# A change to a kernel

A Trainium2 kernel in Tile. Each change is traced through the code before it is run; then its result is given, and at the end why.

## The inputs

From the reference program:

~~~python
D_MODEL = 1024
BATCH = 1
SEQ = 128
DEPTH = 2
DEC_BATCH = 1
DEC_SEQ = 1024
PAST_LEN = 128
GRID_W = 64
D_MIX = 2 * D_MODEL
N_MIXERS = 4
D_BRANCH = D_MIX // N_MIXERS
HEAD_DIM = 64
N_HEADS = D_BRANCH // HEAD_DIM
N_DIR = 2
CHUNK = 64
CONV_W = 4
CONV_PAD = ((CONV_W - 1) // 2, CONV_W // 2)
LRU_C = 8.0
LORA_W = 64
LORA_A = 64
ROPE_BASE = 100.0
EPS = 1e-6
P_MLSTM = 5 * D_BRANCH + 4 * N_HEADS
P_LRU = 2 * D_BRANCH
P_RET = 4 * D_BRANCH
RWKV_SHIFT = 3 * D_BRANCH + LORA_W + LORA_A
P_RWKV = RWKV_SHIFT + D_BRANCH
P_IN = P_MLSTM + P_LRU + P_RET + P_RWKV
SPLITS = [P_MLSTM, P_MLSTM + P_LRU, P_MLSTM + P_LRU + P_RET]
kernel_name = 'hybrid_parallel_heads_diffusion_step'
~~~

The reference program's inputs, by name, type and shape:

~~~text
x_prompt: float32 [1, 128, 1024]
x_sample: float32 [1, 1024, 1024]
c: float32 [1, 1024]
state_mlstm_c: float32 [1, 2, 2, 8, 64, 64]
state_mlstm_n: float32 [1, 2, 2, 8, 64]
state_mlstm_m: float32 [1, 2, 2, 8]
state_lru_h: float32 [1, 2, 2, 512]
state_ret_r: float32 [1, 2, 2, 8, 64, 64]
state_rwkv_s: float32 [1, 2, 2, 8, 64, 64]
c_ctx: float32 [1024]
norm_g: float32 [2, 1024]
w_mod: float32 [2, 1024, 3072]
b_mod: float32 [2, 3072]
w_in: float32 [2, 1024, 7840]
w_out: float32 [2, 2048, 1024]
mlstm_gate_b: float32 [2, 32]
lru_conv_w: float32 [2, 4, 512]
lru_conv_b: float32 [2, 512]
lru_gate_w: float32 [2, 2, 2, 8, 64, 64]
lru_gate_b: float32 [2, 2, 2, 512]
lru_lambda: float32 [2, 2, 512]
ret_theta: float32 [2, 2, 8]
rwkv_mu: float32 [2, 1664]
rwkv_w0: float32 [2, 2, 512]
rwkv_w2: float32 [2, 2, 64, 512]
rwkv_a0: float32 [2, 2, 512]
rwkv_a2: float32 [2, 2, 64, 512]
rwkv_kk: float32 [2, 512]
rwkv_ka: float32 [2, 512]
rwkv_rk: float32 [2, 512]
final_g: float32 [1024]
~~~

## The kernel

This version passes the check below. Parts that the changes do not touch are left out, as marked.

~~~python
import numpy as np
from contextlib import ExitStack
import concourse.bass as bass
import concourse.bacc as _bacc
import concourse.tile as _tile
from concourse import mybir
from concourse.bass_utils import run_bass_kernel_spmd
F32 = mybir.dt.float32
F32R = mybir.dt.float32r
ACT = mybir.ActivationFunctionType
ALU = mybir.AluOpType
AXX = mybir.AxisListType.X
PSUM = bass.MemoryType.PSUM
DRAM = bass.MemoryType.DRAM
MUL, ADD, SUB, MAX, MIN = ALU.mult, ALU.add, ALU.subtract, ALU.max, ALU.min
D = 1024
KT = 8
NPT = 128
NST = 1024
T = NPT + NST
CH3 = 384
# ... lines 22 to 25 left out
class B:
# ... lines 27 to 29 left out
        self.st = ExitStack()
        self.anchors = None
    def pool(self, name, bufs=1, space=None, **kw):
        if space is not None:
            kw["space"] = space
        return self.st.enter_context(self.tc.tile_pool(name=name, bufs=bufs, **kw))
    def tt(self, e, out, a, b, op):
        return e.tensor_tensor(out=out, in0=a, in1=b, op=op)
    def stt(self, e, out, a, sc, b, op0, op1):
        assert e is self.v
        return e.scalar_tensor_tensor(out=out, in0=a, scalar=sc, in1=b, op0=op0, op1=op1)
    def ts(self, e, out, a, s1, op0, s2=None, op1=None):
        if s2 is None:
            return e.tensor_scalar(out=out, in0=a, scalar1=s1, scalar2=None, op0=op0)
        return e.tensor_scalar(out=out, in0=a, scalar1=s1, scalar2=s2, op0=op0, op1=op1)
    def act(self, out, a, f, scale=1.0, bias=0.0):
        return self.a.activation(out=out, in_=a, func=f, scale=scale, bias=bias)
    def mm(self, out, l, r, start=True, stop=True):
        i = self.t.matmul(out, l, r, start=start, stop=stop)
        if self.anchors is not None:
            self.anchors.append(i)
        return i
    def dma(self, out, in_):
        return self.s.dma_start(out=out, in_=in_)
# ... lines 54 to 74 left out
    def rw_shift(self, q, u, s, grid):
        mu, omu = self.rc["mu"][:, q:q + 1], self.rdc["omu"][:, q:q + 1]
        self.act(s, u, ACT.Identity, scale=omu)
        if not grid:
            for pp, k in self.parts(q, 832):
                so, ui = (s[pp, 1:], u[pp, :-1]) if k == 0 else (s[pp, :-1], u[pp, 1:])
                self.stt(self.v, so, ui, mu[pp], so, MUL, ADD)
            return
        for pp, k in self.parts(q, 416):
            if k < 2:
                sv, uv = (x[pp].rearrange("p (r w) -> p r w", w=64) for x in (s, u))
                so, ui = (sv[:, :, 1:64], uv[:, :, 0:63]) if k == 0 else (sv[:, :, 0:63], uv[:, :, 1:64])
            else:
                so, ui = (s[pp, 64:], u[pp, :-64]) if k == 2 else (s[pp, :-64], u[pp, 64:])
            self.stt(self.v, so, ui, mu[pp], so, MUL, ADD)
    def pst(self, tag="a"):
        return self.rps.tile([128, 512], F32, tag=tag, name=tag, bufs=2 if tag == "a" else 1)
    def rw_layer(self, l, col):
        self.rc = col
        rl = self.rl
        d = self.rdc = {}
        def newc(n, w):
            d[n] = rl.tile([128, w], F32, name="rwc_" + n)
            return d[n]
        self.ts(self.v, newc("omu", 13), col["mu"], -1.0, MUL, 1.0, ADD)
        self.ts(self.v, newc("w0h", 8), col["w0"], 0.5, MUL)
        self.ts(self.v, newc("a0h", 8), col["a0"], 0.5, MUL)
        self.ts(self.v, newc("ka2", 4), col["ka"], 0.5, MUL)
        self.ts(self.v, newc("ka1", 4), col["ka"], -0.5, MUL, 1.0, ADD)
        self.lw = rl.tile([128, 2, 512], F32, name="lora_w")
        self.dma(self.lw, self.i["rwkv_lora"][l])
        self.lx = rl.tile([128, T], F32, name="lora_x")
        for grid, s in ((False, slice(0, NPT)), (True, slice(NPT, T))):
            u = self.rt.tile([128, NST], F32, tag="ld", name="lu")[:, :s.stop - s.start]
            self.dma(u, self.uc("lwla", 0)[:, s])
            self.rw_shift(12, u, self.lx[:, s], grid)
        self.act(self.lx[0:64], self.lx[0:64], ACT.Tanh)
    def headsum(self, out_fn, src, n):
        for o in range(0, n, 512):
            ps = self.pst()
            self.mm(ps, self.c["bones"], src[:, o:o + 512])
            out_fn(ps, slice(o, o + 512))
    def rw_all(self, l):
        units = [(0, 0), (0, 1), (None, 0)] + [(p, su) for p in (1, 2, 3) for su in range(2)]
        for p in range(4):
            self.yc(3, p)
        P, S = {}, {}
        self.anchors = []
        def prepare(n):
            p, su = units[n]
            S[n] = {"f": self.rw_prep(P[p], "f", 8 * su), "b": self.rw_prep(P[p], "b", 0 if p is None else 8 - 8 * su)}
            for dn in "fb":
                self.rw_scores(dn, S[n][dn])
            with self.tc.high_priority(offset=HP2):
# ... lines 129 to 142 stand in the diff
                prepare(n + 2)
            if n + 1 < len(units):
# ... lines 145 to 151 stand in the diff
        grid = p is not None
        W = NST if grid else 4 * NPT
        segs = [(p, slice(0, NST))] if grid else [(q, slice(NPT * q, NPT * q + NPT)) for q in range(4)]
        src = slice(NPT, T) if grid else slice(0, NPT)
        X = dict(p=p, W=W, segs=segs, src=src)
        ld = lambda tag, name: rt.tile([128, NST], F32, tag=tag, name=name)[:, :W]
        for j, n in enumerate("rkv"):
            u = ld("ld", "u_" + n)
            X[n] = rp.tile([128, NST], F32, tag="s_" + n, name="s_" + n)[:, :W]
            for q, s in segs:
                self.dma(u[:, s], self.uc("rw_" + n, q)[:, src])
                self.rw_shift(4 * j + q, u[:, s], X[n][:, s], grid)
        r, k, v = X["r"], X["k"], X["v"]
        kk = X["kk"] = rp.tile([128, NST], F32, tag="kk", name="kk")[:, :W]
        for q, s in segs:
            self.ts(self.v, kk[:, s], k[:, s], col["kk"][:, q:q + 1], MUL)
        sq = ld("ld", "sq")
        self.act(sq, kk, ACT.Square)
        rn = ld("ld2", "rn")
        self.headsum(lambda ps, s: self.ts(self.v, rn[:, s], ps, 1e-24, MAX), sq, W)
        self.act(rn, rn, ACT.Ln)
        self.act(rn, rn, ACT.Exp, scale=-0.5)
        self.tt(self.g, kk, kk, rn, MUL)
        X["bo"] = self.dr.tile([128, NST], F32, tag="bo", name="bo")[:, :W]
        rk = ld("ld", "rk")
        for q, s in segs:
            self.stt(self.v, rk[:, s], r[:, s], col["rk"][:, q:q + 1], k[:, s], MUL, MUL)
        bs = ld("ld2", "bs")
        self.headsum(lambda ps, s: self.tt(self.v, bs[:, s], ps, v[:, s], MUL), rk, W)
# ... lines 181 to 208 stand in the diff
        di = "fb".index(dn)
        ch = lambda x: x.rearrange("p (c t) -> p c t", t=64)
        rt, rd = self.rt, self.rd
        tl = lambda tag: rt.tile([128, 512], F32, tag=tag, name=tag, bufs=TB)
        if X["p"] is None:
            segs = [(q, s, slice(0, NPT)) for q, s in X["segs"]]
        else:
            segs = [(X["p"], slice(0, 512), slice(NPT + 64 * c0, NPT + 64 * c0 + 512))]
        r, k, kk = (X[n][:, tk] for n in ("r", "k", "kk"))
        tw, ta, bb = tl("tw"), tl("ta"), tl("bb")
        for h, dst, b0 in ((0, tw, d["w0h"]), (1, ta, d["a0h"])):
            ps = self.pst()
            for q, s, x in segs:
                self.mm(ps[:, s], self.lw[HV[h], di, 128 * q:128 * q + 128], self.lx[HV[h], x])
                self.act(dst[:, s], ps[:, s], ACT.Tanh, scale=0.5, bias=b0[:, 4 * di + q:4 * di + q + 1])
        self.ts(self.v, tw, tw, 1.0, ADD)
        if dn == "f":
            self.v.tensor_tensor_scan(out=bb, data0=c["scan64"][:, 0:512], data1=tw, initial=0.0, op0=MUL, op1=ADD)
        else:
            self.v.tensor_tensor_scan(out=bb[:, ::-1], data0=c["scan64"][:, 1:513][:, ::-1], data1=tw[:, ::-1],
                                      initial=0.0, op0=MUL, op1=ADD)
        P = tw
        self.act(P, bb, ACT.Exp, scale=-CE)
        self.act(bb, bb, ACT.Exp, scale=CE)
# ... lines 233 to 237 left out
        AR = rd.tile([128, 8, 2, 64], F32, tag="AR" + dn, name="AR")
# ... lines 239 to 249 left out
        for q, s, _ in segs:
# ... lines 251 to 253 left out
        return dict(c0=c0, PL=PL, AR=AR, BK=BK, t12=t12)
    def rw_scores(self, dn, s):
        SC = s["SC"] = self.rd.tile([128, 8, 2, 128], F32, tag="SC" + dn, name="SC")
# ... lines 257 to 265 left out
    def rw_tokens(self, X, dn, s):
        rd, c0, AR, SC = self.rd, s["c0"], s["AR"], s["SC"]
# ... lines 268 to 276 left out
        ps = self.pst().rearrange("p (g x) -> p g x", x=128)
# ... lines 278 to 281 left out
        ps = self.pst().rearrange("p (g h x) -> p g h x", h=2, x=64)
# ... lines 283 to 296 left out
    def rw_solve(self, S):
        rt, dr, v = self.rt, self.dr, self.v
# ... lines 299 to 325 left out
    def rw_mid(self, S):
        rt = self.rt
        rows = lambda e, q: slice(64 * q + 32 * e, 64 * q + 32 * e + 32)
        cols = lambda e: slice(32 - 32 * e, 64 - 32 * e)
        D = [(e, S[dn], q) for e, dn in enumerate("fb") for q in range(2)]
# ... lines 331 to 334 left out
        ps = bps()
# ... lines 336 to 340 left out
        ps = bps()
# ... lines 342 to 345 left out
        ps = bps()
# ... lines 347 to 352 left out
        for dn in "fb":
            AR, SC, UV = (S[dn][n] for n in ("AR", "SC", "UV"))
# ... lines 355 to 361 left out
        for dn in "fb":
            SC, UV = S[dn]["SC"], S[dn]["UV"]
# ... lines 364 to 372 left out
        p, rd = X["p"], self.rd
        D, pu = {}, {}
# ... lines 375 to 426 left out
        self.act(e, ax, ACT.Exp, scale=-1.0)
# ... lines 428 to 437 left out
    def chain(self, prev, ins):
        if prev is not None:
            self.tc.add_manual_dep(ins.ins, prev.ins.name,
                                   mybir.DependencyInfo(mybir.DependencyClass.NoSync, mybir.DependencyReason.DATA),
                                   reason="bank")
        return ins
    def tok_norm_gate(self, pool, ps, y, p, m, gname, k2, tags, pt_tag):
        c = self.c
        sq = pool.tile([128, 18, 64], F32, tag=tags[0], name="nsq")
        yv = y.rearrange("p i (h d) -> p (i h) d", d=64)
        self.act(sq, yv, ACT.Square)
        ss = pool.tile([128, 18], F32, tag="nss", name="nss")
        self.v.tensor_reduce(out=ss, in_=sq, op=ADD, axis=AXX)
        self.act(ss, ss, ACT.Ln, scale=1.0 / (64 * k2 * k2), bias=c["eps"])
        self.act(ss, ss, ACT.Exp, scale=-0.5)
        self.tt(self.g, yv, yv, ss[:, :, None].broadcast_to([128, 18, 64]), MUL)
        g = pool.tile([128, T], F32, tag=tags[1], name="ng")
        self.dma(g, self.uc(gname, p))
        sg = sq.rearrange("p a d -> p (a d)")
# ... lines 457 to 469 left out
    def ml_layer(self, l):
        c = self.c
        self.load_consts(self.mp, ("mlm_f", "mlm_b"))
        tp = self.mp
# ... lines 474 to 476 left out
        ps = self.xps
        with self.tc.tile_pool(name="ml_gate", bufs=1, side=RIGHT) as gp:
# ... lines 479 to 553 left out
    def ml_pair(self, l, p):
        c = self.c
        H = (slice(0, 64), slice(64, 128))
        mp, ps = self.mq, self.xps
        uq = self.uc("ml_q", p)
        Q = []
# ... lines 560 to 577 left out
        for g in range(0, 9, 3):
            G = slice(g, g + 3)
# ... lines 580 to 582 left out
            kw = mp.tile([128, 3, 2, 2, 64], F32, tag="kw", name="mkw")
# ... lines 584 to 606 left out
            W = mp.tile([128, 2, 3, 128], F32, tag="W", name="mW", bufs=MLB)
# ... lines 608 to 624 left out
            hd = mp.tile([128, 2, 3, 2, 64], F32, tag="kw", name="mhd")
# ... lines 626 to 641 left out
        self.act(o, o, ACT.Tanh, scale=0.5)
# ... lines 643 to 646 left out
        rp = self.tp
# ... lines 648 to 666 left out
    def rt_pair(self, l, p):
        c, dd = self.c, self.rtd
        H = (slice(0, 64), slice(64, 128))
        rp, ps = self.tq, self.xps
        X = {}
        rcos = rp.tile([128, 9, 2, 64], F32, tag="U", name="rcos").rearrange("p i h e -> p (i h e)")[:, :NST]
        rsin = rp.tile([128, 9, 2, 64], F32, tag="R", name="rsin").rearrange("p i h e -> p (i h e)")[:, :NST]
# ... lines 674 to 676 left out
            x = X[n] = rp.tile([128, T], F32, tag=n, name="rt" + n)
# ... lines 678 to 691 left out
        D = rp.tile([128, 2, 128], F32, tag="D", name="rtD")
        E = rp.tile([128, 3, 2, 2, 64], F32, tag="kw", name="rtE")[:, 0].rearrange("p h d e -> p h (d e)")
# ... lines 694 to 703 left out
        QX = []
# ... lines 705 to 711 left out
        R = rp.tile([128, 9, 2, 64], F32, tag="R", name="rtR")
# ... lines 713 to 716 left out
            kw = rp.tile([128, 3, 2, 2, 64], F32, tag="kw", name="rkw")
# ... lines 718 to 739 left out
            sd = rp.tile([128, 2, 3, 128], F32, tag="kw", name="rsd")
# ... lines 741 to 757 left out
    def lr_layer(self, l, col):
# ... lines 759 to 762 left out
        sp = d["sp"] = lp.tile([128, 8], F32, name="lr_sp")
# ... lines 764 to 768 left out
    def lr_pair(self, l, p):
        c, dd = self.c, self.lrd
        col = dd["col"]
        lp, ps = self.lq, self.xps
# ... lines 773 to 776 left out
        W = lambda j: cw[:, 4 * j + p:4 * j + p + 1]
        self.act(xc, xb, ACT.Identity, scale=W(1), bias=col["cb"][:, p:p + 1])
# ... lines 779 to 785 left out
        for d in range(2):
            tr, ti = tl("tr"), tl("ti")
            for gi, dst in ((0, tr), (1, ti)):
                for o in range(0, T, CH3):
                    pt = ps.tile([128, 512], F32, tag="x2", name="lrg")
# ... lines 791 to 815 left out
        sg = tl("tr")
# ... lines 817 to 819 left out
    def open_main(self):
        self.consts()
        self.modp = self.pool("mod")
        self.dr = self.pool("dr1", bufs=2, space=DRAM)
        self.dr0 = self.pool("dr0", space=DRAM)
        self.params()
    def pmain(self):
        return self.mainps.tile([128, 512], F32, tag="main", name="main")
    def params(self):
        p = self.modp
        self.par = {}
        for n in ("ng", "fg", "bmod"):
# ... lines 832 to 834 left out
            self.par[n] = t
        sc = p.tile([128, KT, 2], F32, name="silu_c")
        t = p.tile([128, KT, 2], F32, name="c_in")
        self.dma(t, self.i["cT"])
        self.act(sc, t, ACT.Tanh, scale=0.5)
        self.stt(self.v, sc, sc, 1.0, t, ADD, MUL)
        self.ts(self.v, sc, sc, 0.5, MUL)
        self.sc = sc
        self.mod = [p.tile([128, 24, 2], F32, name="mod%d" % l) for l in range(2)]
    def modulation(self, l, ms, pool, tag="raw", bufs=2):
        for m in ms:
            w = pool.tile([128, KT, 128], F32, tag=tag, name="wmod", bufs=bufs)
            self.dma(w, self.i["w_mod"][l, m])
            ps = self.pmain()
# ... lines 849 to 880 stand in the diff
                if m % 2:
                    self.stt(self.v, hl[:, m, s], xs[:, m, s], sh, hh[:, m, s].bitcast(F32), ADD, SUB)
# ... lines 883 to 888 stand in the diff
    def in_proj(self, l, wp, sp, hh, hl, mods):
        n = 0
        mods = list(mods)
        rh = wp.tile([128, 3, KT, 128], F32R, name="wring_h")
        rl = wp.tile([128, 3, KT, 128], F32R, name="wring_l")
        pos = 0
        for t_, (kind, name, p, tiles) in enumerate(JOBS):
            nt = len(tiles)
            if pos + nt > 3:
                pos = 0
            with self.tc.high_priority(offset=HP2):
                for z, t in enumerate(tiles):
                    raw = wp.tile([128, KT, 128], F32, tag="raw", name="raw", bufs=2)
                    self.dma(raw, self.i["w_in"][l, t])
                    self.split_w(raw, rh[:, pos + z], rl[:, pos + z])
            hi, lo = rh[:, pos:pos + nt], rl[:, pos:pos + nt]
            pos += nt
            if kind == "C":
                dst = self.U[l, name, p] = self.dr0.tile([128, T], F32, name="u_%s_%d_%d" % (name, p, l))
                units = [(dst[:, o:o + CH3], slice(o, o + CH3), CH3) for o in range(0, T, CH3)]
            else:
                dst = self.U[l, name, p] = self.dr0.tile([9, 128, 256], F32, name="ut_%s_%d_%d" % (name, p, l))
                units = [(dst[i], slice(128 * i, 128 * i + 128), 256) for i in range(9)]
            for d, s, w in units:
                ps = self.pmain()
                j = 0
                for k in range(KT):
                    for a, b in ((hi, hh), (hi, hl), (lo, hh)):
                        if kind == "C":
                            x, y = a[:, 0, k], b[:, k, s]
                        else:
                            x, y = b[:, k, s], a[:, :, k]
                        self.mm(ps[:, :w], x, y, start=(j == 0), stop=(j == 3 * KT - 1))
                        j += 1
                with self.tc.high_priority(offset=HP2):
                    q = sp.tile([128, CH3], F32, tag="st", name="st", bufs=3)
                    if n % 2:
                        self.a.copy(q[:, :w], ps[:, :w])
                    else:
                        self.v.tensor_copy(q[:, :w], ps[:, :w])
                    n += 1
                    self.dma(d, q[:, :w])
            if mods and t_ > 8:
# ... lines 932 to 938 stand in the diff
            c = slice(o, o + CH3)
            yh = yp.tile([128, 4, CH3], F32R, tag="yh", name="yh")
            yl = yp.tile([128, 4, CH3], F32R, tag="yl", name="yl")
            for j, k in enumerate(ks):
                raw = yp.tile([128, CH3], F32, tag="yr", name="yr", bufs=1)
                self.dma(raw, self.Y[l, g, k][:, c])
                self.split_w(raw, yh[:, j], yl[:, j])
            for m in range(8):
                raw = wp.tile([128, 4, 128], F32, tag="oraw", name="oraw")
                hi = wp.tile([128, 4, 128], F32R, tag="owh", name="owh")
                lo = wp.tile([128, 4, 128], F32R, tag="owl", name="owl")
                self.dma(raw[:, :nk], self.i["w_out"][l, g, m][:, ks[0]:ks[0] + nk])
                self.split_w(raw[:, :nk], hi[:, :nk], lo[:, :nk])
                if o == 0:
                    X[m] = self.dr0.tile([128, T], F32, name="x_%d_%d_%d_%d" % (l, g, ks[0], m))
                xi = sp.tile([128, CH3], F32, tag="x", name="xi")
                self.dma(xi, self.X[m][:, c])
                ps = self.pmain()
                j = 0
# ... lines 958 to 979 stand in the diff
        self.ones = self.modp.tile([128, 128], F32, name="ones")
        self.v.memset(self.ones, 1.0)
# ... lines 982 to 996 stand in the diff
            def yc(m, p):
# ... lines 998 to 1016 stand in the diff
                    self.mp = Q("mp", **R)
                    self.ml_layer(l)
                    self.mq = Q("mq", **R)
                    for p in range(4):
                        self.ml_pair(l, p)
                    with ExitStack() as st2:
                        Q = lambda n, b=1, **kw: st2.enter_context(tc.tile_pool(name=n + "_%d" % l, bufs=b, **kw))
                        self.lp = Q("lp", **R)
                        self.lr_layer(l, self.load_cols(self.lp, l, ("cw", "cb", "lam", "gb", "h0"), "lr_"))
                        self.lq = Q("lq", **R)
                        for p in range(4):
                            self.lr_pair(l, p)
                    with ExitStack() as st2:
                        Q = lambda n, b=1, **kw: st2.enter_context(tc.tile_pool(name=n + "_%d" % l, bufs=b, **kw))
                        self.tp = Q("tp", **R)
                        self.rt_layer(l)
                        self.tq = Q("tq", **R)
# ... lines 1034 to 1067 stand in the diff
        for n in names:
            a = self.i["p_" + pre + n]
            col[n] = pool.tile([128, a.shape[2]], F32, name="c_" + pre + n)
            self.dma(col[n], a[l])
        return col
HP1 = 1000000
HP2 = 2000000
RIGHT = "right"
RDB = 2
SPREAD = 0.9
MB = 1
MLB = 1
YOB = 1
TB = 1
HV = (slice(0, 64), slice(64, 128))
def jobs():
    r, order = [], []
    t = 0
    def add(kind, name, p, n=1):
        nonlocal t
        r.append((kind, name, p, list(range(t, t + n))))
        t += n
    def ml(p):
# ... lines 1091 to 1097 left out
    def rt(p):
# ... lines 1099 to 1111 left out
def host_consts():
# ... lines 1113 to 1116 left out
    r["c_bones"] = np.kron(np.eye(2), np.ones((64, 64))).astype(np.float32)
# ... lines 1118 to 1128 left out
    r["c_rt_pos"] = np.stack([127 - np.arange(128), np.arange(128)], 1).astype(np.float32)
    tok = np.arange(NST)
    fr = np.float32(100.0) ** (-np.arange(16, dtype=np.float32) / np.float32(16))
    ang = np.concatenate([(tok // 64).astype(np.float32)[:, None] * fr, (tok % 64).astype(np.float32)[:, None] * fr], 1)
    cos, sin = np.cos(ang).T, np.sin(ang).T
    r["c_rcos"] = np.ascontiguousarray(np.tile(cos, (4, 1)))
    r["c_rsin"] = np.ascontiguousarray(np.tile(np.concatenate([-sin, sin], 0), (2, 1)))
    return r
def host(I):
    L = 2
    A = {k: np.asarray(v) for k, v in I.items()}
    r = host_consts()
    cont = np.ascontiguousarray
    x = np.concatenate([A["x_prompt"][0], A["x_sample"][0]], 0)
# ... lines 1143 to 1148 stand in the diff
    r["ng"] = flat(A["norm_g"])
    r["fg"] = flat(A["final_g"][None])
    w = A["w_in"]
    o_lr, o_rt, o_rw = 2592, 2592 + 1024, 2592 + 1024 + 2048
    gt = np.zeros((L, D, 128), np.float32)
    for d, s_ in ((0, 0), (64, 8), (32, 16), (96, 24)):
        gt[:, :, d:d + 8] = w[:, :, 2560 + s_:2560 + s_ + 8]
    src = {"ml_q": 0, "ml_k": 512, "ml_v": 1024, "ml_o": 1536, "ml_g": 2048, "lr_x": o_lr, "lr_g": o_lr + 512,
           "rt_q": o_rt, "rt_k": o_rt + 512, "rt_v": o_rt + 1024, "rt_g": o_rt + 1536,
           "rw_r": o_rw, "rw_k": o_rw + 512, "rw_v": o_rw + 1024, "lwla": o_rw + 1536, "rw_g": o_rw + 1664}
    tiles = []
    for kind, name, p, ts in JOBS:
        if name == "ml_gate":
            tiles.append(gt)
        elif name == "ml_vo":
            for n in ("ml_v", "ml_o"):
                tiles.append(w[:, :, src[n] + 128 * p:src[n] + 128 * p + 128])
        else:
            for j in range(len(ts)):
                o = src[name] + 128 * (p * len(ts) + j)
                tiles.append(w[:, :, o:o + 128])
    wi = np.stack(tiles, 1)
    r["w_in"] = cont(wi.reshape(L, len(tiles), 8, 128, 128).transpose(0, 1, 3, 2, 4))
    r["w_out"] = cont(A["w_out"].reshape(L, 4, 4, 128, 8, 128).transpose(0, 1, 4, 3, 2, 5))
    gb = np.zeros((L, 128, 1), np.float32)
# ... lines 1174 to 1179 stand in the diff
    r["mlstm_cn0"] = pairs(cn)
    r["ret_r0"] = pairs(A["state_ret_r"][0])
    r["ret_theta"] = cont(A["ret_theta"].reshape(L, 1, 16))
    r["rwkv_s0"] = cont(A["state_rwkv_s"][0].reshape(L, 2, 4, 2, 64, 64).transpose(0, 1, 2, 3, 5, 4).reshape(L, 2, 4, 128, 64))
    r["rwkv_lora"] = cont(np.concatenate([A["rwkv_w2"], A["rwkv_a2"]], 2).transpose(0, 2, 1, 3))
    gw = np.zeros((L, 4, 128, 4, 128), np.float32)
    for h in range(8):
        s_ = slice(64 * (h % 2), 64 * (h % 2) + 64)
        gw[:, h // 2, s_, :, s_] = A["lru_gate_w"][:, :, :, h].reshape(L, 4, 64, 64).transpose(0, 2, 1, 3)
    r["lru_gw"] = gw
    for n, k in (("cw", "lru_conv_w"), ("cb", "lru_conv_b"), ("lam", "lru_lambda"), ("gb", "lru_gate_b")):
        r["p_lr_" + n] = cols(A[k].reshape(L, -1))
    r["p_lr_h0"] = cols(A["state_lru_h"][0].reshape(L, -1))
    for n, k in (("mu", "mu"), ("w0", "w0"), ("a0", "a0"), ("kk", "kk"), ("ka", "ka"), ("rk", "rk")):
        r["p_rw_" + n] = cols(A["rwkv_" + k].reshape(L, -1))
    return r
OUTS = {"yT": (8, 128, T), "mlstm_cn": (2, 4, 128, 2, 65), "mlstm_m": (2, 2, 8, 1), "lru_h": (2, 2, 4, 128, 1),
        "ret_r": (2, 4, 128, 2, 64), "rwkv_s": (2, 2, 4, 128, 64)}
def unpack(o):
    cont = np.ascontiguousarray
    y = o["yT"].reshape(D, T).T
    up = lambda a: cont(a.reshape(2, 4, 2, 64, 2, a.shape[-1]).transpose(0, 2, 1, 4, 3, 5).reshape(2, 2, 8, 64, -1))
    cn = up(o["mlstm_cn"])
    sw = o["rwkv_s"].reshape(2, 2, 8, 64, 64).transpose(0, 1, 2, 4, 3)
    return (cont(y[:NPT])[None], cont(y[NPT:])[None], cont(cn[..., :64])[None], cont(cn[..., 64])[None],
            cont(o["mlstm_m"][..., 0])[None], cont(o["lru_h"].reshape(2, 2, 512))[None], up(o["ret_r"])[None],
            cont(sw)[None])
def kernel(**inputs):
# ... lines 1208 to 1210 left out
    ins = {n: nc.dram_tensor("in_" + n, a.shape, dt(a), kind="ExternalInput").ap() for n, a in arrays.items()}
# ... lines 1212 to 1216 left out
~~~

## The check

Each version is built for the chip and then run in the instruction-level simulator with its race detector on. The run must end, and the outputs must be finite and agree with the reference within bounds. A version can fail by a data race, a semaphore race, a deadlock, NaN or inf, wrong values, a read of memory that it has not written, or a refusal by the build. The simulator fills memory that was never written with NaN and refuses most reads of bytes that still belong to an earlier tile. Tile gives a tile its slot at its first write; tiles of one tag take their slots in the order in which the code first writes them, while other ready work may be reordered; a deadlock over slots is found when the kernel is built. The race detector takes semaphore waits and drains, with what follows from them, as order. Queue order serves between TensorE's matmuls and transposes, except in the row-tile case below; on another engine it does not order a compute instruction's write after an earlier compute instruction's read, whatever the distance. It also counts as data races, when nothing orders them, two engines on one PSUM bank and 32-partition quadrant, reads included; two matmuls from different row tiles of one tiling mode into one bank and quadrant; and two Pool instructions in which different Q7 cores both read or both write the same 16 partitions, the cores being counted from each operand's start partition. A wait on an engine's compute instruction covers its earlier compute instructions. Most reads of SBUF or PSUM bytes last written under another tensor's name are refused, padding included.

## Change 1, to the kernel above

~~~diff
--- before.py
+++ after.py
@@ -129,14 +129,18 @@
                 self.rw_solve(S[n])
             for dn in "fb":
                 self.rw_tokens(P[p], dn, S[n][dn])
-            if n + 1 < len(units) and units[n + 1][0] != p:
-                P[units[n + 1][0]] = self.rw_block(l, units[n + 1][0])
+        def block(n):
+            if n < len(units) and units[n][0] not in P:
+                P[units[n][0]] = self.rw_block(l, units[n][0])
         P[0] = self.rw_block(l, 0)
         prepare(0)
         prepare(1)
+        block(2)
         with self.tc.high_priority(offset=HP2):
             self.rw_mid(S[0])
         for n, (p, su) in enumerate(units):
+            if su or p is None:
+                self.rw_gate(P[p])
             with self.tc.high_priority(offset=HP2):
                 self.rw_chain(l, P[p], su, S[n], S[n - 1] if su else None)
             if n + 2 < len(units):
@@ -145,7 +149,8 @@
                 with self.tc.high_priority(offset=HP2):
                     self.rw_mid(S[n + 1])
             if su or p is None:
-                self.rw_final(l, P.pop(p))
+                self.rw_final(l, P[p])
+            block(n + 3)
     def rw_block(self, l, p):
         c, col = self.c, self.rc
         rp, rt = self.rp, self.rt
@@ -181,28 +186,41 @@
         self.dma(X["bo"], bs)
         X["y"] = rp.tile([128, NST], F32, tag="y", name="y", bufs=2)[:, :W]
         return X
+    def rw_gate(self, X):
+        W = X["W"]
+        ld = lambda tag, name: self.rt.tile([128, NST], F32, tag=tag, name=name)[:, :W]
+        g, t = ld("ld2", "g"), ld("ld", "tg")
+        for q, s in X["segs"]:
+            self.dma(g[:, s], self.uc("rw_g", q)[:, X["src"]])
+        self.silu2(t, g, g)
+        b = ld("ld", "bg")
+        self.dma(b, X["bo"])
+        self.stt(self.v, b, b, 0.5, g, MUL, MUL)
+        X["A"], X["B"] = g, b
     def rw_final(self, l, X):
         c, y, W = self.c, X["y"], X["W"]
-        ld = lambda tag, name: self.rt.tile([128, NST], F32, tag=tag, name=name)[:, :W]
-        sq = ld("ld", "ysq")
-        self.act(sq, y, ACT.Square)
-        rn = ld("ld2", "yrn")
-        self.headsum(lambda ps, s: self.act(rn[:, s], ps, ACT.Ln, scale=1.0 / 64, bias=c["eps"]), sq, W)
-        self.act(rn, rn, ACT.Exp, scale=-0.5)
-        self.tt(self.g, y, y, rn, MUL)
-        vb = ld("ld2", "vb")
-        self.dma(vb, X["bo"])
-        self.tt(self.g, y, y, vb, ADD)
-        g = ld("ld2", "g")
-        for q, s in X["segs"]:
-            self.dma(g[:, s], self.uc("rw_g", q)[:, X["src"]])
-        self.silu2(sq, g)
-        self.stt(self.v, y, y, 0.5, sq, MUL, MUL)
-        for q, s in X["segs"]:
-            self.dma(self.Y[l, 3, q][:, X["src"]], y[:, s])
-    def silu2(self, out, g):
-        self.act(out, g, ACT.Tanh, scale=0.5)
-        self.stt(self.v, out, out, 1.0, g, ADD, MUL)
+        H = [slice(o, o + 512) for o in range(0, W, 512)]
+        q = [self.rt.tile([128, 512], F32, tag="yq", name="yq", bufs=2) for h in H]
+        for z, h in zip(q, H):
+            self.act(z, y[:, h], ACT.Square)
+        for z in q:
+            ps = self.pst()
+            self.mm(ps, c["bones"], z)
+            self.act(z, ps, ACT.Ln, scale=1.0 / 64, bias=c["eps"])
+        for z in q:
+            self.act(z, z, ACT.Exp, scale=-0.5)
+        for z, h in zip(q, H):
+            self.tt(self.g, z, z, X["A"][:, h], MUL)
+            self.stt(self.v, z, z, 0.5, y[:, h], MUL, MUL)
+            self.tt(self.v, y[:, h], z, X["B"][:, h], ADD)
+            for p, s in X["segs"]:
+                a, b = max(s.start, h.start), min(s.stop, h.stop)
+                if a < b:
+                    o = X["src"].start - s.start
+                    self.dma(self.Y[l, 3, p][:, a + o:b + o], y[:, a:b])
+    def silu2(self, t, g, out=None):
+        self.act(t, g, ACT.Tanh, scale=0.5)
+        self.stt(self.v, t if out is None else out, t, 1.0, g, ADD, MUL)
     def rw_prep(self, X, dn, c0):
         c, d = self.c, self.rdc
         tk = slice(64 * c0, 64 * c0 + 512)
@@ -849,32 +867,34 @@
             for k in range(KT):
                 self.mm(ps[:, 0:2], w[:, k], self.sc[:, k], start=(k == 0), stop=(k == KT - 1))
             self.ts(self.v, self.mod[l][:, m], ps[:, 0:2], self.par["bmod"][:, 24 * l + m:24 * l + m + 1], ADD)
-    def sumsq(self, pool, m, x, o, w=CH3):
-        if m == 0:
-            if o == 0:
-                self.ss = pool.tile([128, T], F32, tag="ss", name="ss")
-            self.act(self.ss[:, o:o + w], x, ACT.Square)
-        else:
-            q = pool.tile([128, w], F32, tag="ssq", name="ssq", bufs=2)
-            self.act(q, x, ACT.Square)
-            self.tt(self.v, self.ss[:, o:o + w], self.ss[:, o:o + w], q, ADD)
-    def rstd(self, pool):
-        r = pool.tile([128, T], F32, tag="rstd", name="rstd")
-        for o in range(0, T, CH3):
-            ps = self.pmain()
-            self.mm(ps[:, :CH3], self.ones, self.ss[:, o:o + CH3])
-            self.act(r[:, o:o + CH3], ps[:, :CH3], ACT.Ln, scale=1.0 / D, bias=self.c["eps"])
-            self.act(r[:, o:o + CH3], r[:, o:o + CH3], ACT.Exp, scale=-0.5)
-        return r
-    def norm_h(self, l, pool, xs, hh, hl):
-        r = self.rstd(pool)
+    def modulation0(self, pool, ps, between):
+        n = 0
+        for g in range(4):
+            pr = ps.tile([128, 512], F32, tag="row", name="row")
+            for kk in range(4):
+                w = pool.tile([128, 2, 512], F32, tag="w0", name="w0", bufs=4)
+                self.dma(w, self.i["w_mod0"][g, kk])
+                if n % 2 == 0:
+                    between(n // 2)
+                n += 1
+                for j in range(2):
+                    self.mm(pr[0:2], self.sc[:, 2 * kk + j], w[:, j], start=(kk + j == 0), stop=(kk + j == 4))
+            row = pool.tile([2, 512], F32, tag="row", name="mrow", bufs=2)
+            self.a.copy(row, pr[0:2])
+            pc = ps.tile([128, 512], F32, tag="col", name="col")[:, 0:8].rearrange("p (i c) -> p i c", c=2)
+            for i in range(4):
+                self.mm(pc[:, i], row[:, 128 * i:128 * i + 128], self.c["ident"][0:2, 0:2])
+            self.tt(self.v, self.mod[0][:, 4 * g:4 * g + 4], pc,
+                    self.par["bmod"][:, 4 * g:4 * g + 4, None].broadcast_to([128, 4, 2]), ADD)
+    def scales(self, l, pool):
+        sg = pool.tile([128, KT, 2], F32, name="sg")
+        self.ts(self.v, sg, self.mod[l][:, 8:16], 1.0, ADD)
+        self.tt(self.v, sg, sg, self.par["ng"][:, 8 * l:8 * l + 8, None].broadcast_to([128, KT, 2]), MUL)
+        return sg
+    def norm_h(self, l, xs, sg, r, hh, hl, o):
         mod = self.mod[l]
-        sg = pool.tile([128, KT, 2], F32, tag="sg", name="sg")
-        for m in range(KT):
-            self.ts(self.v, sg[:, m], mod[:, 8 + m], 1.0, ADD, self.par["ng"][:, 8 * l + m:8 * l + m + 1], MUL)
-        for o, w, g in ((0, 128, 0), (128, 256, 1), (384, 384, 1), (768, 384, 1)):
+        for s, g in ((slice(0, 128), 0), (slice(128, 384), 1)) if o == 0 else ((slice(o, o + CH3), 1),):
             for m in range(KT):
-                s = slice(o, o + w)
                 sh = mod[:, m, g:g + 1]
                 self.stt(self.v, xs[:, m, s], xs[:, m, s], sg[:, m, g:g + 1], r[:, s], MUL, MUL)
                 self.act(hh[:, m, s], xs[:, m, s], ACT.Identity, bias=sh)
@@ -883,6 +903,91 @@
                 else:
                     self.ts(self.g, xs[:, m, s], xs[:, m, s], sh, ADD)
                     self.tt(self.g, hl[:, m, s], xs[:, m, s], hh[:, m, s].bitcast(F32), SUB)
+    def first_norm(self, hh, hl):
+        with ExitStack() as st:
+            xp = st.enter_context(self.tc.tile_pool(name="xs0", bufs=1, side=RIGHT))
+            ps = st.enter_context(self.tc.tile_pool(name="ps0", bufs=1, space=PSUM))
+            xs = xp.tile([128, KT, T], F32, name="xs")
+            ss = xp.tile([128, T], F32, name="ss")
+            r = xp.tile([128, T], F32, name="rstd")
+            def load(m):
+                self.dma(xs[:, m], self.X[m])
+                if m == 0:
+                    self.act(ss, xs[:, m], ACT.Square)
+                else:
+                    q = xp.tile([128, T], F32, tag="ssq", name="ssq", bufs=2)
+                    self.act(q, xs[:, m], ACT.Square)
+                    self.tt(self.v, ss, ss, q, ADD)
+                if m == 7:
+                    for j in range(3):
+                        p = ps.tile([128, 512], F32, tag="ss%d" % j, name="pss")[:, :CH3]
+                        c = slice(CH3 * j, CH3 * j + CH3)
+                        self.mm(p, self.ones, ss[:, c])
+                        self.act(r[:, c], p, ACT.Ln, scale=1.0 / D, bias=self.c["eps"])
+                    self.act(r, r, ACT.Exp, scale=-0.5)
+            self.modulation0(xp, ps, load)
+            sg = self.scales(0, xp)
+            for o in range(0, T, CH3):
+                self.norm_h(0, xs, sg, r, hh, hl, o)
+    def tail(self, l, ks, open_h):
+        tc, tw = self.tc, dict(reuse_waits="tile")
+        nk = len(ks)
+        with ExitStack() as st:
+            P = lambda n, b=1, **kw: st.enter_context(tc.tile_pool(name=n + "_t%d" % l, bufs=b, **kw, **tw))
+            tp, xp = P("tw", side=RIGHT), P("xs", side=RIGHT)
+            ps = P("pt", 4, space=PSUM)
+            hi = tp.tile([128, nk, D], F32R, name="t_hi")
+            lo = tp.tile([128, nk, D], F32R, name="t_lo")
+            for j, k in enumerate(ks):
+                raw = tp.tile([128, D], F32, tag="t_raw", name="t_raw")
+                self.dma(raw, self.i["w_out3"][l, k])
+                self.split_w(raw, hi[:, j], lo[:, j])
+            xs = xp.tile([128, KT, T], F32, name="xs")
+            r = xp.tile([128, T], F32, name="rstd")
+            if l == 0:
+                hh, hl = open_h()
+                sg = self.scales(1, xp)
+            for o in range(0, T, CH3):
+                c = slice(o, o + CH3)
+                yh = tp.tile([128, nk, CH3], F32R, tag="t_yh", name="t_yh", bufs=2)
+                yl = tp.tile([128, nk, CH3], F32R, tag="t_yl", name="t_yl", bufs=2)
+                for j, k in enumerate(ks):
+                    raw = tp.tile([128, CH3], F32, tag="t_yr", name="t_yr", bufs=3)
+                    self.dma(raw, self.Y[l, 3, k][:, c])
+                    self.a.copy(yh[:, j], raw)
+                    self.tt(self.v, yl[:, j], raw, yh[:, j].bitcast(F32), SUB)
+                pss = ps.tile([128, 512], F32, tag="ss", name="pss", bufs=2)[:, :CH3]
+                late = []
+                def sq(m):
+                    q = xp.tile([128, CH3], F32, tag="ssq", name="ssq", bufs=3)
+                    self.act(q, xs[:, m, c], ACT.Square)
+                    late.append(lambda: self.mm(pss, self.ones, q, start=(m == 0), stop=(m == 7)))
+                for m in range(8):
+                    self.dma(xs[:, m, c], self.X[m][:, c])
+                    p = ps.tile([128, 512], F32, tag="main", name="main")
+                    j = 0
+                    for k in range(nk):
+                        for a, b in ((hi, yh), (hi, yl), (lo, yh)):
+                            self.mm(p[:, :CH3], a[:, k, 128 * m:128 * m + 128], b[:, k], start=(j == 0), stop=(j == 3 * nk - 1))
+                            j += 1
+                    if len(late) > 1:
+                        late.pop(0)()
+                    for s0, s1, e in ((0, 128, 0), (128, 384, 1)) if o == 0 else ((0, 384, 1),):
+                        x = xs[:, m, o + s0:o + s1]
+                        self.stt(self.v, x, p[:, s0:s1], self.mod[l][:, 16 + m, e:e + 1], x, MUL, ADD)
+                    if l == 0:
+                        self.dma(self.X[m][:, c], xs[:, m, c])
+                    sq(m)
+                for f in late:
+                    f()
+                self.act(r[:, c], pss, ACT.Ln, scale=1.0 / D, bias=self.c["eps"])
+                self.act(r[:, c], r[:, c], ACT.Exp, scale=-0.5)
+                if l == 0:
+                    self.norm_h(1, xs, sg, r, hh, hl, o)
+                else:
+                    for m in range(8):
+                        self.stt(self.v, xs[:, m, c], xs[:, m, c], self.par["fg"][:, m:m + 1], r[:, c], MUL, MUL)
+                        self.dma(self.o["yT"][m][:, c], xs[:, m, c])
     def split_w(self, raw, hi, lo):
         self.a.copy(hi, raw)
         self.tt(self.g, lo, raw, hi.bitcast(F32), SUB)
@@ -932,7 +1037,7 @@
                 z, m = mods.pop(0)
                 with self.tc.high_priority(offset=HP2):
                     self.modulation(z, [m], wp, "wmod", MB)
-    def out_proj(self, l, g, ks, wp, yp, sp, xs=None, npool=None, at=None):
+    def out_proj(self, l, g, ks, wp, yp, sp, at):
         nk = len(ks)
         X = [None] * 8
         for o in range(0, T, CH3):
@@ -958,22 +1063,20 @@
                 for k in range(nk):
                     for a, b in ((hi, yh), (hi, yl), (lo, yh)):
                         i = self.mm(ps[:, :CH3], a[:, k], b[:, k], start=(j == 0), stop=(j == 3 * nk - 1))
-                        if at is not None:
-                            anchors, n = at
-                            self.chain(anchors[min(len(anchors) - 1, int(len(anchors) * n * SPREAD / 864))], i)
-                            at = (anchors, n + 1)
+                        anchors, n, all_ = at
+                        self.chain(anchors[min(len(anchors) - 1, int(len(anchors) * n * SPREAD / all_))], i)
+                        at = (anchors, n + 1, all_)
                         j += 1
                 for s0, s1, e in ((0, 128, 0), (128, 384, 1)) if o == 0 else ((0, 384, 1),):
-                    out = xi[:, s0:s1] if xs is None else xs[:, m, o + s0:o + s1]
-                    self.stt(self.v, out, ps[:, s0:s1], self.mod[l][:, 16 + m, e:e + 1], xi[:, s0:s1], MUL, ADD)
-                if xs is None:
-                    self.dma(X[m][:, c], xi)
-                else:
-                    if l == 0:
-                        self.dma(X[m][:, c], xs[:, m, c])
-                    self.sumsq(npool, m, xs[:, m, c], o)
+                    self.stt(self.v, xi[:, s0:s1], ps[:, s0:s1], self.mod[l][:, 16 + m, e:e + 1], xi[:, s0:s1], MUL, ADD)
+                self.dma(X[m][:, c], xi)
         self.X = X
-        return at and at[1]
+        return at
+    def open_h(self, l):
+        ph = self.ph = ExitStack()
+        hp = ph.enter_context(self.tc.tile_pool(name="h_%d" % l, bufs=1, reuse_waits="tile"))
+        self.h = hp.tile([128, KT, T], F32R, name="hh"), hp.tile([128, KT, T], F32R, name="hl")
+        return self.h
     def build(self):
         tc = self.tc
         self.open_main()
@@ -982,15 +1085,8 @@
         self.U, self.Y = {}, {}
         self.X = [self.i["xT"][m] for m in range(8)]
         self.st, top = ExitStack(), self.st
-        R = dict(side=RIGHT)
-        xst = ExitStack()
-        xp = xst.enter_context(tc.tile_pool(name="xs_0", bufs=1, **R))
-        xs = xp.tile([128, KT, T], F32, name="xs")
-        for m in range(8):
-            self.dma(xs[:, m], self.X[m])
-        for o in range(0, T, CH3):
-            for m in range(8):
-                self.sumsq(xp, m, xs[:, m, o:o + CH3], o)
+        R, tw = dict(side=RIGHT), dict(reuse_waits="tile")
+        self.first_norm(*self.open_h(0))
         for l in range(2):
             self.uc = lambda n, p: self.U[l, n, p]
             self.ut = self.uc
@@ -998,19 +1094,13 @@
                 self.Y[l, m, p] = self.dr0.tile([128, T], F32, name="y_%d_%d_%d" % (m, p, l))
                 return self.Y[l, m, p]
             self.yc = yc
-            with ExitStack() as ph:
-                P = lambda n, b=1, **kw: ph.enter_context(tc.tile_pool(name=n + "_%d" % l, bufs=b, **kw))
-                hp, wp, sp = P("h"), P("w"), P("st")
+            with self.ph as ph:
+                P = lambda n, b=1, **kw: ph.enter_context(tc.tile_pool(name=n + "_%d" % l, bufs=b, **kw, **tw))
+                wp, sp = P("w"), P("st")
                 self.mainps = P("main", 2, space=PSUM)
-                if l == 0:
-                    self.modulation(0, range(16), wp)
-                hh = hp.tile([128, KT, T], F32R, name="hh")
-                hl = hp.tile([128, KT, T], F32R, name="hl")
-                self.norm_h(l, xp, xs, hh, hl)
-                xst.close()
-                self.in_proj(l, wp, sp, hh, hl, [(0, m) for m in range(16, 24)] + [(1, m) for m in range(24)] if l == 0 else [])
+                self.in_proj(l, wp, sp, *self.h, [(0, m) for m in range(16, 24)] + [(1, m) for m in range(24)] if l == 0 else [])
                 with tc.high_priority(offset=HP1), ExitStack() as st:
-                    Q = lambda n, b=1, **kw: st.enter_context(tc.tile_pool(name=n + "_%d" % l, bufs=b, **kw))
+                    Q = lambda n, b=1, **kw: st.enter_context(tc.tile_pool(name=n + "_%d" % l, bufs=b, **kw, **tw))
                     self.mlrow = self.dr.tile([2, 40, T], F32, tag="mlrow", name="mlrow")
                     self.mldec = self.dr.tile([40, 9], F32, tag="mldec", name="mldec")
                     self.xps = Q("xps", 1, space=PSUM)
@@ -1034,34 +1124,19 @@
                         for p in range(4):
                             self.rt_pair(l, p)
             with ExitStack() as ph:
-                P = lambda n, b=1, **kw: ph.enter_context(tc.tile_pool(name=n + "_%d" % l, bufs=b, **kw))
-                tw = dict(reuse_waits="tile")
+                P = lambda n, b=1, **kw: ph.enter_context(tc.tile_pool(name=n + "_%d" % l, bufs=b, **kw, **tw))
                 self.mainps = P("mo", space=PSUM)
-                wp, yp, sp = P("wo", 2, **tw), P("yo", YOB, **tw), P("so", 3, **tw)
-                with ExitStack() as st:
-                    Q = lambda n, b=1, **kw: st.enter_context(tc.tile_pool(name=n + "_%d" % l, bufs=b, **kw))
-                    with tc.high_priority(offset=HP1):
-                        self.rl, self.rp, self.rt = Q("rw_lora", **R, **tw), Q("rw_pair", **R, **tw), Q("rw_tmp", **R, **tw)
-                        self.rd = Q("rw_dir", RDB, **R, **tw)
-                        self.rps = Q("rw_ps", space=PSUM)
-                        self.rw_layer(l, self.load_cols(self.rl, l, ("mu", "w0", "a0", "kk", "ka", "rk"), "rw_"))
-                        self.rw_all(l)
-                    at, self.anchors = self.anchors, None
-                    n = 0
-                    for g in (0, 1, 2):
-                        n = self.out_proj(l, g, range(4), wp, yp, sp, at=(at, n))
-                    self.out_proj(l, 3, range(3), wp, yp, sp)
-                xst = ExitStack()
-                xp = xst.enter_context(tc.tile_pool(name="xs_%d" % (l + 1), bufs=1, **R))
-                xs = xp.tile([128, KT, T], F32, name="xs")
-                self.mainps = P("ml", 3, space=PSUM)
-                self.out_proj(l, 3, range(3, 4), wp, yp, sp, xs, xp)
-        self.mainps = xst.enter_context(tc.tile_pool(name="mf", bufs=2, space=PSUM))
-        r = self.rstd(xp)
-        for m in range(8):
-            self.stt(self.v, xs[:, m], xs[:, m], self.par["fg"][:, m:m + 1], r, MUL, MUL)
-            self.dma(self.o["yT"][m], xs[:, m])
-        xst.close()
+                wp, yp, sp = P("wo", 2), P("yo", YOB), P("so", 3)
+                with tc.high_priority(offset=HP1):
+                    self.rl, self.rp, self.rt = P("rw_lora", **R), P("rw_pair", **R), P("rw_tmp", **R)
+                    self.rd = P("rw_dir", RDB, **R)
+                    self.rps = P("rw_ps", space=PSUM)
+                    self.rw_layer(l, self.load_cols(self.rl, l, ("mu", "w0", "a0", "kk", "ka", "rk"), "rw_"))
+                    self.rw_all(l)
+                at, self.anchors = (self.anchors, 0, 864 + 144), None
+                for g, ks in ((0, range(4)), (1, range(4)), (2, range(4)), (3, range(2))):
+                    at = self.out_proj(l, g, ks, wp, yp, sp, at)
+            self.tail(l, (2, 3), lambda: self.open_h(1))
         top.close()
     def load_cols(self, pool, l, names, pre):
         col = {}
@@ -1143,6 +1218,7 @@
     r["xT"] = cont(x.T).reshape(8, 128, T)
     r["cT"] = cont(np.stack([A["c_ctx"], A["c"][0]], 1).reshape(8, 128, 2).transpose(1, 0, 2))
     r["w_mod"] = cont(A["w_mod"].reshape(L, 8, 128, 24, 128).transpose(0, 3, 2, 1, 4))
+    r["w_mod0"] = cont(A["w_mod"][0, :, :2048].reshape(4, 2, 128, 4, 512).transpose(3, 0, 2, 1, 4))
     cols = lambda a: cont(a.reshape(a.shape[0], -1, 128).transpose(0, 2, 1))
     flat = lambda a: cont(cols(a).transpose(1, 0, 2).reshape(128, -1))
     r["bmod"] = flat(A["b_mod"])
@@ -1174,6 +1250,7 @@
     for d, s_ in ((0, 0), (64, 8), (32, 16), (96, 24)):
         gb[:, d:d + 8, 0] = A["mlstm_gate_b"][:, s_:s_ + 8]
     r["mlstm_gb"] = gb
+    r["w_out3"] = cont(A["w_out"][:, 1536:].reshape(L, 4, 128, D))
     r["mlstm_m0"] = cont(A["state_mlstm_m"][0][..., None])
     cn = np.concatenate([A["state_mlstm_c"][0], A["state_mlstm_n"][0][..., None]], -1)
     pairs = lambda a: cont(a.reshape(L, 2, 4, 2, 64, a.shape[-1]).transpose(0, 2, 1, 4, 3, 5))
~~~

### Trace

1. Inventory, in diff order.
- `rw_all`: the block call leaves `prepare` for `block(n)`; `rw_gate` is added before `rw_chain`; `P.pop` is gone.
- `rw_gate`/`rw_final`: tags `ld`, `ld2` (rt, one slot) and new `yq` (2 x 2048 B); `silu2` gains `out`.
- `modulation0`, `scales`, `first_norm`: PSUM tags `row`, `col`, `ss0..2`; SBUF `w0`, `row`, `ssq`; input `w_mod0`.
- `norm_h`: one `o` per call.
- `tail`: pools `tw`, `xs`, PSUM `pt` (`main` x4, `ss` x2); input `w_out3`; in-place DRAM `X`.
- `out_proj`: always chained, over 1008 matmuls.
- `open_h` and `build`: pool lifetimes, `reuse_waits="tile"`.

2. Does every `prepare` find its block? Units are (0,0),(0,1),(None,0),(1,0),(1,1),(2,0),(2,1),(3,0),(3,1). `block(2)` makes None before `prepare(2)`. Trip n=0 ends with `block(3)`, making 1, and n=1 runs `prepare(3)`. Trip n=2 ends with `block(5)`, making 2, and n=3 needs it. Trip n=4 makes 3, and n=5 needs it. The `not in P` test needs the pop gone, and it is. Closed.

3. Can `ld`/`ld2`, held from gate to final, block something between them? Gate writes `g` (ld2), `tg` (ld), then `bg` (ld); `tg` is freed by the `silu2` stt. Between gate and final stand chain, `prepare(n+2)` and mid. The printed tags there are `tw`, `ta`, `bb`, and the rd tags; no printed line takes `ld`. `rw_block`, which does, now comes after final. Parts of prep, solve, mid and chain are left out, so this is closed only for printed lines.

4. Does DRAM tag `bo` (pool bufs=2) make a cycle? Block 1 writes a third `bo` at n=0, before gate(0) reads the first at n=1; gate's `g` needs ld2, which `bs` holds until that write. The old order is identical: block 1 inside `prepare(2)`, and `rn` in ld2 ahead of the read in `rw_final`. Under a strict two-slot reading the old kernel would have the very same cycle, yet it builds. So two slots cannot be the effective limit on that edge, and the change leaves the edge's order alone. Block 2 now comes after final(None), which only loosens it. A small doubt stays.

5. Values of the gate: old y = (y*rn + bo)*0.5*silu. New B = bo*0.5*g with g = (tanh+1)*g; z = rn*A, then z*0.5*y, then + B. These are equal. `self.stt(self.v, t if out is None else out, t, 1.0, g, ADD, MUL)` with out=g has equal patterns in and out, so elementwise order holds. The GpSimd multiply reads `z` and `A` in SBUF only, which is legal.

6. Output slices. Grid, second half: h=512:1024, s=0:1024, o=128, target 640:1152. None: seg q=2 is 256:384, o=-256, target 0:128. Both are right. `yq` has two tiles at W=1024, two slots. Each `z` is written first by Square.

7. `modulation0`. Host reshape (4,2,128,4,512), transposed to g,kk,p,j,c, gives `w` [128,2,512], and row chunk 2kk+j matches `sc[:, 2 * kk + j]`. Start holds only at kk=0,j=0; stop only at kk=3,j=1. Output is [2,512], one bank. The column step has K=2, M=128: `row` slice [2,128] with a 2x2 identity gives [128,2]. Four starts share the `col` bank. Does a later start wreck an earlier result? The Trainium skill's PSUM page says `first_mm` clears bits and not data, and each of these is a single-matmul group on its own columns. Closed. The bias broadcast covers bmod columns 0..15, and g=3 fills mod 12..15. `c["ident"]` is set in left-out lines.

8. `first_norm`. `between(n // 2)` at n=0,2,..,14 gives loads 0..7; at m=7 the sums finish and `r` is written whole. PSUM takes 5 banks. SBUF: xs 36864, ss and r 9216, ssq 9216, w0 16384, row 4096, and h 73728 gives about 150 KB, well under 208 KiB. `self.ones` is set above in `build`.

9. Are `hh` and `hl` separate slots though made in one statement? The `mod%d` tiles are likewise made in one expression of a bufs=1 pool and both stay live, so names separate them.

10. `norm_h` at o=0 takes 0:128 and 128:384; otherwise 384 columns. `sg` = (mod+1)*ng as before. In the tail it uses mod[1], filled by the layer-0 `in_proj` list.

11. Chaining. 3 x 288 = 864 plus 3*8*2*3 = 144 gives 1008. Last n=1007 gives index 0.899 of the anchors, in range. Could Y[3,1], final at n=4, form a cycle with an anchor? Anchors belong to the rwkv phase, and no rwkv line waits on `out_proj`; banks come from `mo` against `rw_ps`. No cycle.

12. `tail` operands. `w_out3[l,k]` is rows 1536+128k; ks=(2,3) completes g=3 after range(2). lhsT [128,128], rhs [128,384], both F32R. PSUM is 4+2 = 6 banks after `mo` and `rw_ps` close. SBUF: tp 37376, xp about 46144, h 73728, about 157 KB. Fits.

13. Is `ssq` (3 slots) or `pss` wrong? m=2 pops q0, m=3 pops q1, and the last two run after the loop. `sq(m)` binds its own m and q, so start is at 0 and stop at 7. `pss` is in its own bank, so interleaved `main` groups cannot clear its bits. ScalarE reads it after stop.

14. In-place X: the load of `xs[:, m, c]` precedes the stt, which precedes the store to the same DRAM bytes, which precedes `norm_h` rewriting xs. All are tracked tile accesses. Layer 1 reads `self.X`, which is the right residual.

15. Pool nesting: `open_h(1)` opens on the left while `tw`/`xs` are on the right; the left `wo`, `yo`, `so` are closed by then. `with self.ph as ph` puts `w`, `st` above h. No keyword is passed twice. `yq` adds 4096 B to the rwkv phase; that total cannot be formed from printed lines.

16. Weighing. No printed line gives a fault. The riskiest new access is the long hold of `ld`/`ld2` across chain and prepare, closed on the printed lines by `block(n + 3)` standing after `rw_final`. What remains is 4 KiB of unseen space, the unseen tags, and `ident`. The forecast is a pass.

Verdict before the run: it passes the check (chance of passing: 77 in 100).

### Result

The version passed the check.

## Why change 1 passed

A near version deadlocked:

~~~text
DeadlockException: Deadlock detected!
Tile u_r_12609 (needed by I-12611, InstDMACopy from kernel.py::53) is waiting for a slot of tag 'ld' of pool 'rw_tmp_0' (bufs=1); all of that tag's slots are held by bg_12125.
Tile yq_14287 (needed by I-14289, InstActivation from kernel.py::46) is waiting for a slot of tag 'yq' (without tag= or offset=, a tile's tag is its name) of pool 'rw_tmp_0' (bufs=2); all of that tag's slots are held by yq_12834, yq_14286.
Tile yr_17313 (needed by I-17314, InstDMACopy from kernel.py::53) is waiting for a slot of tag 'yr' (without tag= or offset=, a tile's tag is its name) of pool 'yo_0' (bufs=1); all of that tag's slots are held by yr_17309.
[cut]
~~~

From that version to this one:

~~~diff
--- before.py
+++ after.py
@@ -130,9 +130,11 @@
             for dn in "fb":
                 self.rw_tokens(P[p], dn, S[n][dn])
-            if n + 1 < len(units) and units[n + 1][0] != p:
-                P[units[n + 1][0]] = self.rw_block(l, units[n + 1][0])
+        def block(n):
+            if n < len(units) and units[n][0] not in P:
+                P[units[n][0]] = self.rw_block(l, units[n][0])
         P[0] = self.rw_block(l, 0)
         prepare(0)
         prepare(1)
+        block(2)
         with self.tc.high_priority(offset=HP2):
             self.rw_mid(S[0])
@@ -148,5 +150,6 @@
                     self.rw_mid(S[n + 1])
             if su or p is None:
-                self.rw_final(l, P.pop(p))
+                self.rw_final(l, P[p])
+            block(n + 3)
     def rw_block(self, l, p):
         c, col = self.c, self.rc
~~~

The easiest break is the `ld` slot of `rw_tmp` (one slot). `rw_gate` leaves `bg` in it, and `rw_final` reads it last, as `X["B"]`. Anything ordered between the two that needs `ld` must wait for that final. Here `block(n + 3)` stands after `self.rw_final(l, P[p])`, so `u_r` of the next block follows the release.

The near version called `rw_block` inside `prepare`. At n=2 the gate of the None block runs, then `prepare(4)` builds block 2, then the final follows. The message shows this: `u_r_12609` waits for `ld`, held by `bg_12125`.

Final cannot slip ahead. Its `self.pst()` shares tag `a` with the two `headsum` calls of block 2, and tiles of one tag are first written in code order. Those `headsum` tiles wait on `sq`, which takes `ld` after `u_r`. So `u_r` waits for `bg`, `bg` for final, and final for `headsum`. The single held `yq_12834`, followed by the pair `yq_14286` and `yq_14287`, fits the 512-wide None block and then a 1024-wide one. That the cycle closes through tag `a`, and at n=2, is likely; the message names only the slots. The deciding rule comes from the stated slot order and the message.

On a chip. No chip run of this version is shown, and a pass in the simulator leaves that open.

The trace in hindsight. The forecast was right. Step 3 decided it, with `rw_block`, "which does, now comes after final"; step 16 named that hold as the riskiest.

Step 2 is false in "The `not in P` test needs the pop gone": the pops would fall at n=1, 2, 4, 6 and 8, while `block(n + 3)` there asks for pairs 1, 2, 3 and then nothing, so no popped pair is built again.

Step 3 did not follow tag `a`, the likely link that keeps final from running early. Step 4 guessed about the effective `bo` limit; the pass settles that no deadlock arises, not why. Steps 3, 7 and 15 left open unseen tags, `ident` and the `yq` space; the pass settles these.

To carry over. When a tile in a one-slot tag is made early and held until a later read, list every first write of that tag in code order between the two, helper calls included. Then check whether the releasing code shares another tag, PSUM included, with those writers.
